# Layer with attention, recurrence, convolution, memory attention and squared-ReLU feed-forward network

A Trainium2 kernel in Tile, and a series of changes to it. Each change is traced through the code, then its result is given.

The kernel keeps 1088 token columns transposed, features on partitions, and works on them in two groups of 512 and 576 columns (`GR`). Most fp32 products are three FP32R matmuls on high and low halves made by `split`, accumulated in PSUM and evacuated by the Vector or Scalar engine. The first half projects the inputs and runs the attention, recurrent and convolution lanes into `mix_d`; the second half adds the output projection and memory attention to the residual tiles `xT`. The up projection runs 16 units of a two-by-two block scheme with seven products, on operand forms `hb`, five of which `forms` writes, and its hidden rows go through `hid_d` to the down projection. Semaphores are derived from the traced reads and writes, and tiles share the slots of their tags: 16 for "ap", 16 for "xt", 12 for "aq" and 4 for "tm".

## The inputs

The reference program's inputs, by name, type and shape:

~~~text
x_prompt: float32 [1, 1024, 1024]
x_sample: float32 [1, 64, 1024]
mem_prompt: float32 [1, 256, 1024]
cache_conv: float32 [1, 1, 30, 256]
cache_fox_k: float32 [1, 1, 512, 4, 64]
cache_fox_v: float32 [1, 1, 512, 4, 64]
cache_fox_logf: float32 [1, 1, 512, 4]
state_hgrn: float32 [1, 1, 4, 64, 64]
cache_sb_k: float32 [1, 1, 512, 4, 64]
cache_sb_v: float32 [1, 1, 512, 4, 64]
cache_mem_k: float32 [1, 1, 256, 4, 256]
cache_mem_v: float32 [1, 1, 256, 4, 256]
norm_mix: float32 [1, 1024]
w_in: float32 [1, 1024, 3076]
b_fox_f: float32 [1, 4]
conv_w: float32 [1, 31, 256]
conv_b: float32 [1, 256]
conv_ln_g: float32 [1, 256]
conv_ln_b: float32 [1, 256]
hgrn_lb: float32 [1, 256]
hgrn_norm: float32 [1, 64]
w_out: float32 [1, 1024, 1024]
norm_mem: float32 [1, 1024]
w_mq: float32 [1, 1024, 1024]
w_mk: float32 [1, 1024, 1024]
w_mv: float32 [1, 1024, 1024]
w_mo: float32 [1, 1024, 1024]
norm_ffn: float32 [1, 1024]
w_up: float32 [1, 1024, 4096]
w_down: float32 [1, 4096, 1024]
norm_final: float32 [1024]
~~~

## The kernel

This version passes the check below. Parts that the changes do not touch are left out, as marked.

~~~python
from contextlib import ExitStack
import concourse.bass as bass
import concourse.tile as tile
from concourse import mybir
from concourse._compat import with_exitstack
from concourse.masks import make_identity
F32 = mybir.dt.float32
F32R = mybir.dt.float32r
BF16 = mybir.dt.bfloat16
U8 = mybir.dt.uint8
AF = mybir.ActivationFunctionType
ALU = mybir.AluOpType
PSUM = bass.MemoryType.PSUM
DRAM = bass.MemoryType.DRAM
P = 128
D = 1024
KD = D // P
SP = 1024
SS = 64
T = SP + SS
PAST = 512
G = 256
H = 4
HD = 64
CW = 31
NMEM = 256
DFF = 4096
EPS = 1e-6
NEG = -2.0 ** 100
C_CVA, C_CVG, C_FQ, C_FK, C_FV, C_FF = 0, 256, 512, 768, 1024, 1280
C_HQ, C_HF, C_HI, C_HG = 1284, 1540, 1796, 2052
C_SQ, C_SK, C_SV = 2308, 2564, 2820
P_COST = 18.0
PROJ_ORDER = "sb0 h0 sb1 ff cv fox0 h1 fox1 kv".split()
PR_PROJ, PR_ATT, PR_HGRN, PR_CONV, PR_MM, PR_END = (i * 10 ** 6 for i in (1, 2, 3, 4, 5, 10))
class Need:
    def __init__(self, key):
        self.key = key
@with_exitstack
def kernel_body(ctx: ExitStack, tc: tile.TileContext, *args):
# ... lines 41 to 50 left out
    w_up, w_down = w_up[0], w_down[0]
    def rows(ap):
        return ap[0, 0].rearrange("t h d -> t (h d)")
    def mm(out, lhsT, rhs, start, stop, **kw):
        nc.tensor.matmul(out, lhsT=lhsT, rhs=rhs, start=start, stop=stop, **kw)
    def act(out, in_, func, **kw):
        nc.scalar.activation(out=out, in_=in_, func=func, **kw)
    V, Q = nc.vector, nc.gpsimd
    nc.scalar.preload_act_table_set("natural_log_exp_and_others")
    const = ctx.enter_context(tc.tile_pool(name="const", bufs=1))
    ident = const.tile([P, P], F32, name="ident")
    make_identity(nc, ident)
    ident_bf = const.tile([P, P], BF16, name="ident_bf")
    V.tensor_copy(out=ident_bf, in_=ident)
    ones = const.tile([P, P], F32, name="ones")
    V.memset(ones, 1.0)
    ones_b = const.tile([P, P], F32, name="ones_b")
# ... lines 68 to 70 left out
    def causal(name, strict):
        m = const.tile([P, P], BF16, name=name)
        Q.memset(m, 0.0)
        Q.affine_select(out=m, in_=m, compare_op=ALU.is_ge, fill=NEG, base=-1 if strict else 0,
                        pattern=[[-1, P]], channel_multiplier=1)
        m2 = const.tile([P, SS], BF16, name=name + "2")
        Q.memset(m2, 0.0)
        for o in (0, 64):
            Q.affine_select(out=m2[o:o + 64], in_=m2[o:o + 64], compare_op=ALU.is_ge, fill=NEG,
                            base=-1 if strict else 0, pattern=[[-1, SS]], channel_multiplier=1)
        return m, m2
# ... lines 82 to 84 left out
    LEVELS = (64, 32, 16, 8, 4, 2, 1)
    for m in LEVELS[1:]:
        nb = 64 // m
        f = const.tile([P, nb], F32, name=f"lf{m}", tag="lvlf", bufs=1)
# ... lines 89 to 93 left out
        u = const.tile([P, nb], U8, name=f"lu{m}")
        Q.tensor_copy(out=u, in_=f)
        lvl[m] = u
    def gain(src, name, queue=Q):
        t = const.tile([P, KD], F32, name=name)
        queue.dma_start(out=t, in_=src.rearrange("(k p) -> p k", p=P))
        return t
# ... lines 101 to 103 left out
    cvec = const.tile([P, 3, 2], F32, name="cvec")
    for j, v in enumerate((conv_b, conv_ln_g, conv_ln_b)):
        Q.dma_start(out=cvec[:, j, :], in_=v[0].rearrange("(k p) -> p k", p=P))
    hnorm = const.tile([P, 1], F32, name="hnorm")
    for o in (0, 64):
        Q.dma_start(out=hnorm[o:o + 64], in_=hgrn_norm[0].rearrange("(p o) -> p o", o=1))
    bff = const.tile([4, 1], F32, name="bff")
    Q.dma_start(out=bff, in_=b_fox_f[0].rearrange("(p o) -> p o", o=1))
    def rstd_chain(pool, n, mean_sq, tag, scale=1.0, parts=P, out=None, tiles=None):
# ... lines 113 to 116 left out
        else:
            v, y, t = (out if c == "y" and out is not None else pool.tile([P, n], F32, name="rs" + c, **g)[:parts]
# ... lines 119 to 126 left out
    def softplus_tail(out, z):
        act(out, z, AF.Abs)
        act(out, out, AF.Exp, scale=-1.0)
        act(out, out, AF.Ln, bias=1.0)
    def sigmoid(out, z):
        softplus_tail(out, z)
        V.scalar_tensor_tensor(out=out, in0=z, scalar=0.0, in1=out, op0=ALU.min, op1=ALU.subtract)
        act(out, out, AF.Exp)
    def split(hi, lo, src):
        act(hi, src, AF.Copy)
        V.tensor_tensor(out=lo, in0=src, in1=hi.bitcast(F32), op=ALU.subtract)
    wp = ctx.enter_context(tc.tile_pool(name="wp", bufs=2))
    early = {}
    def fetch_w(src, r0, kt, c0, cols=P):
        raw = wp.tile([P, KD, P], F32, name="wr", tag="wr")[:, :kt, :cols]
        nc.sync.dma_start(out=raw, in_=src[r0:r0 + kt * P, c0:c0 + cols].rearrange("(k p) c -> p k c", p=P))
        return raw
    def load_w(src, r0, kt, c0, dst=None):
        raw = early.pop(c0) if src is w_in and c0 in early else fetch_w(src, r0, kt, c0)
        hi, lo = dst or (wp.tile([P, KD, P], F32R, name=nm, tag=nm) for nm in ("wh", "wl"))
        split(hi[:, :kt], lo[:, :kt], raw)
        return hi, lo
    def mm3(ps, w, a, kt=KD, group=0):
        prio = tc.cur_priority
        for k in range(kt):
            ah, al = a(k)
            mm(ps, w[0][:, k], ah, k == 0, False)
            if group:
                tc.cur_priority = 5 * k
            mm(ps, w[0][:, k], al, False, False)
            mm(ps, w[1][:, k], ah, False, k == kt - 1)
            if group and k % group == group - 1:
                tc.cur_priority = prio
    dram = ctx.enter_context(tc.tile_pool(name="dram", bufs=1, space=DRAM))
    xT_d = dram.tile([P, KD, T], F32, name="xT_d")
    pj_d = dram.tile([12, P, T], F32, name="pj_d")
    mkT_d = dram.tile([KD, P, NMEM], F32, name="mkT_d")
    mix_d = dram.tile([KD, P, T], F32, name="mix_d")
    x2_d = dram.tile([KD, P, T], F32, name="x2_d")
    hid_d = dram.tile([DFF // P, P, T], F32, name="hid_d")
    rms_d = dram.tile([P, 576], F32, name="rms_d")
    TT = [(i * P, P) for i in range(SP // P)] + [(SP, SS)]
    CH = [(0, 512), (512, 256), (768, 320)]
    GR = ((0, 512, [(0, 512)]), (512, 576, [(0, 320), (320, 256)]))
    pools = [ctx.enter_context(tc.tile_pool(name="ap", bufs=16))]
    mx = ExitStack()
    hx_ = mx.enter_context(tc.tile_pool(name="hx", bufs=16))
    def pair(which):
        return [pools[which].tile([P, 576], F32R, name="ap", tag="ap") for _ in range(2)]
    def pair0():
        return [hx_.tile([P, 512], F32R, name="hx", tag="hx") for _ in range(2)]
    hx = [[pair0() for _ in range(KD)], [pair(0) for _ in range(KD)]]
    def h_at(k, t0, n):
        g = 0 if t0 < 512 else 1
        t0 -= GR[g][0]
        return hx[g][k][0][:, t0:t0 + n], hx[g][k][1][:, t0:t0 + n]
    ps_mm = mx.enter_context(tc.tile_pool(name="ps_mm", bufs=2, space=PSUM))
    att = mx.enter_context(tc.tile_pool(name="att", bufs=2))
    wk = mx.enter_context(tc.tile_pool(name="wk", bufs=2))
    rb = wk.tile([P, T], F32, name="rb", tag="rb", bufs=1)
    with ExitStack() as pa:
        xa = pa.enter_context(tc.tile_pool(name="xa", bufs=1))
        ps_a = pa.enter_context(tc.tile_pool(name="ps_a", bufs=4, space=PSUM))
        ss = xa.tile([P, 9], F32, name="ss")
        V.memset(ss, 0.0)
        junk = att.tile([P, 2, D], BF16, name="junk", tag="vn")
        xt = []
        for i, (t0, n) in enumerate(TT):
            xt.append((att.tile([P, T], F32, name=f"xt{i}", tag=("vn", "qT")[i - 7])[:, :D] if i >= 7 else
                       xa.tile([P, D], F32, name=f"xt{i}")))
# ... lines 197 to 200 left out
        def stats(c0, cn, tiles):
# ... lines 202 to 209 left out
            pr = ps_a.tile([P, 512], F32, name="pr", tag="pr", bufs=1)
            for j, i in enumerate(tiles):
                n = TT[i][1]
                dg = xa.tile([P, P], F32, name="dg", tag="dg", bufs=2)
# ... lines 214 to 216 left out
        for c0, cn in CH:
            tiles = [i for i, (t0, n) in enumerate(TT) if c0 <= t0 < c0 + cn]
            for k in range(KD):
                px = ps_a.tile([P, 512], F32, name="px", tag="px")
# ... lines 221 to 227 left out
                xs = xa.tile([P, 512], F32, name="xs", tag="xs", bufs=4)
# ... lines 229 to 234 left out
    ps_zl = mx.enter_context(tc.tile_pool(name="ps_zl", bufs=1, space=PSUM))
    ps_zs = mx.enter_context(tc.tile_pool(name="ps_zs", bufs=1, space=PSUM))
    ps_tr = mx.enter_context(tc.tile_pool(name="ps_tr", bufs=1, space=PSUM))
    ps_hg = mx.enter_context(tc.tile_pool(name="ps_hg", bufs=1, space=PSUM))
    ps_cv = mx.enter_context(tc.tile_pool(name="ps_cv", bufs=1, space=PSUM))
    hc = mx.enter_context(tc.tile_pool(name="hc", bufs=1))
    flip = [0]
    def evac(out, in_):
        flip[0] = (flip[0] + 1) % 4
        if flip[0]:
            act(out, in_, AF.Copy)
        else:
            V.tensor_copy(out=out, in_=in_)
    pending = [None, 0]
    def flush():
        if pending[0]:
            pending[0]()
        pending[0] = None
    def project(c0, sink, src=w_in, moving=h_at, chunks=CH):
        together([(c0, sink)], src, moving, chunks)
    def products(work):
        ps = ps_mm.tile([P, 512], F32, name="pm", tag="mm")
        prio, tc.cur_priority = tc.cur_priority, PR_MM + pending[1]
        work(ps)
        pending[1] += 24
        tc.cur_priority = prio
        return ps
    def hand_over(later):
        if pending[0]:
            pending[0]()
        pending[0] = later
    def together(parts, src=w_in, moving=h_at, chunks=CH):
        ws = [load_w(src, 0, KD, c0) for c0, _ in parts]
        for j, (t0, n) in enumerate(chunks):
            for w, (_, sink) in zip(ws, parts):
                ps = products(lambda ps: mm3(ps[:, :n], w, lambda k: moving(k, t0, n), group=4))
                hand_over(sink(ps[:, :n], j))
    def project_narrow(c0, cols, sink):
        w = fetch_w(w_in, 0, KD, c0, cols)
        for j, (t0, n) in enumerate(CH):
            def work(ps):
                for part in range(2):
                    for k in range(KD):
                        c = 32 * (k % 4)
                        mm(ps[c:c + cols, :n], w[:, k], h_at(k, t0, n)[part].bitcast(F32), part == 0 and k < 4,
                           part == 1 and k >= 4)
            ps = products(work)
            hand_over(sink(ps[:, :n], j))
    def natural(src, j, out_p, out_s, cs, keep=None):
        t0, n = CH[j]
        i0, nf = t0 // P, n // P
        ps = ps_mm.tile([P, 4, P], F32, name="pn", tag="mm")
# ... lines 287 to 289 left out
        d = keep[:, i0:i0 + (n + P - 1) // P] if keep is not None else wk.tile([P, 4, P], F32, name="nat", tag="nat")
# ... lines 291 to 295 left out
    def memory_kv():
        mT = [pair0() for _ in range(KD)]
        for i in range(2):
            mt = wp.tile([P, KD, P], F32, name="mt", tag="wr")
            nc.sync.dma_start(out=mt, in_=mem_prompt[i * P:(i + 1) * P].rearrange("p (k c) -> p k c", k=KD))
            for kb in range(2):
                ps = ps_mm.tile([P, 4, P], F32, name="psmt", tag="mm")
# ... lines 303 to 306 left out
        def memory(k, t0, n):
            return mT[k][0][:, :n], mT[k][1][:, :n]
        def sink(out, m, is_k):
            def run(ps, j):
                s = wk.tile([P, 512], F32, name="mkvT", tag="st")
# ... lines 312 to 314 left out
                def later():
                    pn = ps_mm.tile([P, 4, P], F32, name="pn", tag="mm")
                    for i in range(2):
                        nc.tensor.transpose(pn[:, i], s[:, i * P:(i + 1) * P], ident)
                    d = wk.tile([P, 4, P], F32, name="mnat", tag="nat")
                    act(d[:, :2], pn[:, :2], AF.Copy)
                    nc.sync.dma_start(out=rows(out).rearrange("(i p) c -> p i c", p=P)[:, :, m * P:(m + 1) * P],
                                      in_=d[:, :2])
# ... lines 323 to 329 left out
    def spill(slot):
        def sink(ps, j):
            t0, n = CH[j]
            s = wk.tile([P, 512], F32, name="sp", tag="st")
            V.tensor_tensor(out=s[:, :n], in0=ps, in1=rb[:, t0:t0 + n], op=ALU.mult)
            nc.sync.dma_start(out=pj_d[slot][:, t0:t0 + n], in_=s[:, :n])
        return sink
# ... lines 337 to 339 left out
    def project_qkv(kind, hp, cq, ck, cv, cache_k, cache_v, outs):
        cs = slice(hp * P, (hp + 1) * P)
        qT = att.tile([P, T], F32, name="qT", tag="qT")
        kT = att.tile([P, T], F32, name="kT", tag="kT", bufs=1)
        vn = att.tile([P, 9, P], F32, name="vn", tag="vn")
        def sink_q(ps, j):
            t0, n = CH[j]
            V.scalar_tensor_tensor(out=qT[:, t0:t0 + n], in0=ps, scalar=HD ** -0.5, in1=rb[:, t0:t0 + n],
                                   op0=ALU.mult, op1=ALU.mult)
        def sink_k(ps, j):
            t0, n = CH[j]
            V.tensor_tensor(out=kT[:, t0:t0 + n], in0=ps, in1=rb[:, t0:t0 + n], op=ALU.mult)
            return lambda: natural(kT[:, t0:t0 + n], j, outs[0], outs[1], cs)
        def sink_v(ps, j):
            t0, n = CH[j]
            s = wk.tile([P, 512], F32, name="vT", tag="st")
            V.tensor_tensor(out=s[:, :n], in0=ps, in1=rb[:, t0:t0 + n], op=ALU.mult)
            return lambda: natural(s, j, outs[2], outs[3], cs, keep=vn)
# ... lines 358 to 371 left out
    def score_buf(name):
        turn[0] = (turn[0] + 1) % 3
        return wk.tile([P, 1024], F32, name=name, tag=f"wb{turn[0]}", bufs=1)
    def halves(t):
        return t[:, :PAST], t[:, PAST:]
    def caches(hp, cache_k, cache_v):
        cs = slice(hp * P, (hp + 1) * P)
        kn, vc = (t.rearrange("p (i c) -> p i c", i=4) for t in halves(score_buf("kv")))
        kc = halves(wk.tile([P, 1024], F32R, name="kc", tag="wt"))
        nc.sync.dma_start(out=vc, in_=rows(cache_v)[:, cs].rearrange("(i p) c -> p i c", p=P))
        nc.sync.dma_start(out=kn, in_=rows(cache_k)[:, cs].rearrange("(i p) c -> p i c", p=P))
        ps = ps_tr.tile([P, 4, P], F32, name="pc", tag="tr")
        for j in range(4):
            nc.tensor.transpose(ps[:, j], kn[:, j], ident)
        split(*kc, ps.rearrange("p j t -> p (j t)"))
        return kc, vc
    def sb_chain(z, n):
        a = score_buf("sba")
        Q.memset(a[:, n - 1:n], 0.0)
        v, z1 = a[:, :n - 1], z[:, :n - 1]
        softplus_tail(v, z1)
        V.scalar_tensor_tensor(out=v, in0=z1, scalar=0.0, in1=v, op0=ALU.min, op1=ALU.subtract)
        V.tensor_tensor_scan(out=v[:, ::-1], data0=z[:, n - 1:0:-1], data1=v[:, ::-1], initial=-NEG,
                             op0=ALU.add, op1=ALU.subtract)
        act(v, v, AF.Exp, scale=-1.0)
        return a[:, :n]
    def fox_chain(z, n):
        mxv = wk.tile([P, 2], F32, name="fm", tag="fm", bufs=4)
        V.tensor_reduce(out=mxv[:, 0:1], in_=z, axis=mybir.AxisListType.X, op=ALU.max, negate=True)
        p = score_buf("fp")[:, :n]
        act(p, z, AF.Exp, bias=mxv[:, 0:1], accum_out=mxv[:, 1:2])
        V.reciprocal(out=mxv[:, 1:2], in_=mxv[:, 1:2])
        act(p, p, AF.Copy, scale=mxv[:, 1:2])
        return p
    def key_T(p, n):
        aT = wk.tile([P, 8, P], F32, name="aT", tag="wt")
        nj = (n + P - 1) // P
        for jb in range(0, nj, 4):
            je = min(nj, jb + 4)
            ps = ps_tr.tile([P, 4, P], F32, name="pt", tag="tr")
# ... lines 412 to 421 left out
    def score_tile(n, h2):
        if n > 512 or h2:
            return ps_zl.tile([P, 1024], F32, name="z", tag="zl")
        return ps_zs.tile([P, 512], F32, name="z", tag="zs")
    def attend(hp, kind, mask, chain, cache_k, cache_v, mix_slot):
        qT, kT, vn = tiles[kind, hp]
        k = [att.tile([P, T], F32R, name=nm, tag=nm, bufs=1) for nm in ("kh", "kl")]
# ... lines 429 to 432 left out
        for i in range(8):
            n = P * (i + 1)
            zs, aTs = [None, None], []
            q = [wk.tile([P, P], F32R, name=nm, tag=nm, bufs=1) for nm in ("qh", "ql")]
# ... lines 437 to 460 left out
            pv = ps_tr.tile([P, P], F32, name="pv", tag="tr")
# ... lines 462 to 464 left out
            o = wk.tile([P, P], F32, name="o", tag="o")
# ... lines 466 to 483 left out
        pv = ps_tr.tile([P, P], F32, name="pvs", tag="tr")
# ... lines 485 to 488 left out
        o = wk.tile([P, P], F32, name="os", tag="o")
# ... lines 490 to 493 left out
    lfn = wk.tile([P, 9, 4], F32, name="lfn", tag="lfn", bufs=1)
    ckx = wk.tile([P, SP + PAST + SS], BF16, name="ckx", tag="ckx", bufs=1)
    neg1 = const.tile([P, 4, P], BF16, name="neg1")
    Q.memset(neg1, 0.0)
    Q.memset(ckx, 0.0)
    neg2 = const.tile([P, 2, P], BF16, name="neg2")
# ... lines 500 to 503 left out
    qbd = const.tile([P, 2, P], F32R, name="qbd")
    Q.memset(qbd.bitcast(F32), 0.0)
    def ck_sum(src, n, d0):
        c = wk.tile([4, 512], F32, name="cks_", tag="nat")
        V.tensor_tensor_scan(out=c[:, :n], data0=src, data1=src, initial=prev[0] if prev[0] is not None else 0.0,
                             op0=ALU.add, op1=ALU.bypass)
        prev[0] = wk.tile([4, 1], F32, name="ckl", tag="ckl")
        V.tensor_copy(out=prev[0], in_=c[:, n - 1:n])
        for c0 in range(0, n, 256):
            w = min(256, n - c0)
            cc = c[:, c0:c0 + w]
            part = wk.tile([4, 3, 256], BF16, name="ckp", tag="ckp", bufs=1)
            for i in range(3):
                V.tensor_copy(out=part[:, i, :w], in_=cc)
                if i < 2:
# ... lines 519 to 521 left out
    def ck_cache():
        prev[0] = None
        lc = wk.tile([P, 4, 4], F32, name="lc", tag="lc", bufs=1)
        nc.sync.dma_start(out=lc, in_=cache_fox_logf[0, 0].rearrange("(i p) h -> p i h", p=P))
        ps = ps_cv.tile([P, 4, P], F32, name="plc", tag="cv")
        for j in range(4):
            nc.tensor.transpose(ps[:4, j], lc[:, j], ident)
        lf = wk.tile([4, PAST], F32, name="lfc", tag="nat")
        V.tensor_copy(out=lf.rearrange("p (a b) -> p a b", a=4), in_=ps[:4])
        ck_sum(lf, PAST, SP)
    def sink_f(ps, j):
        t0, n = CH[j]
        fz = wk.tile([4, 512], F32, name="fz", tag="nat")[:, :n]
        fl = wk.tile([4, 512], F32, name="fl", tag="st")[:, :n]
        act(fz, ps[0:4], AF.Copy)
        for i in range(1, 4):
            V.tensor_tensor(out=fz, in0=ps[32 * i:32 * i + 4], in1=fz, op=ALU.add)
        V.tensor_tensor(out=fz, in0=fz, in1=rb[0:4, t0:t0 + n], op=ALU.mult)
        act(fz, fz, AF.Identity, bias=bff)
        softplus_tail(fl, fz)
        V.scalar_tensor_tensor(out=fl, in0=fz, scalar=0.0, in1=fl, op0=ALU.min, op1=ALU.subtract)
        def later():
            pl = ps_cv.tile([P, 4, 4], F32, name="plf", tag="cv")
# ... lines 545 to 559 left out
        def plain(*slots):
            for slot, c0 in slots:
                project(c0, spill(slot))
                done.add(slot)
                yield 1
        sb = (C_SQ, C_SK, C_SV, cache_sb_k, cache_sb_v, (sk_p, sk_s, sv_p, sv_s))
        fox = (C_FQ, C_FK, C_FV, cache_fox_k, cache_fox_v, (fk_p, fk_s, fv_p, fv_s))
        def ff():
            project_narrow(C_FF, 4, sink_f)
            yield 1
# ... lines 570 to 600 left out
    HW = CW - 1
    CN = 288
    def ct_(name, tag, n=CN):
        return hc.tile([P, n], F32, name=name, tag=tag)
    cw = hc.tile([CW, G], F32, name="cw", tag="cy0")
    nc.sync.dma_start(out=cw, in_=conv_w[0])
    cwT = const.tile([P, 2, CW], F32, name="cwT")
    hist = hc.tile([HW, G], F32, name="hist", tag="cy1")
    nc.sync.dma_start(out=hist, in_=cache_conv[0, 0])
    ps = ps_cv.tile([P, 4, 64], F32, name="pcw", tag="cv")
# ... lines 611 to 614 left out
    hT = const.tile([P, 2, HW], F32, name="hT")
    V.tensor_copy(out=hT, in_=ps[:, 2:4, :HW])
    def lane_conv():
        tails = [None, None]
        for t0, n in [(t, min(CN, SP - t)) for t in range(0, SP, CN)] + [(SP, SS)]:
            last = t0 + n >= SP
            ys, exts = [], []
            for ct in range(2):
# ... lines 623 to 636 left out
                if not last:
                    tails[ct] = hc.tile([P, HW], F32, name=f"tl{ct}", tag=f"tl{ct}", bufs=2)
# ... lines 639 to 649 left out
            if last:
                ps = ps_cv.tile([P, G], F32, name="pco", tag="cv")
# ... lines 652 to 656 left out
            pm = ps_cv.tile([P, 512], F32, name="pme", tag="cv")
# ... lines 658 to 664 left out
            pv2 = ps_cv.tile([P, 512], F32, name="pva", tag="cv")
# ... lines 666 to 677 left out
    CX = 384
    def ht(name, tag=None, bufs=None):
        return hc.tile([P, CX], F32, name=name, tag=tag or name, **({"bufs": bufs} if bufs else {}))
    KZ = 2
    ky = [hc.tile([P, CX], F32, name=f"ky{i}") for i in range(KZ)]
    qz = [hc.tile([P, 2, CX], F32, name=f"qz{i}") for i in range(KZ)]
    sc = hc.tile([P, 4, 2, P], F32, name="hsc")
    for tz in ky + qz + [sc]:
        Q.memset(tz, 0.0)
    def lane_hgrn():
        state = {}
        step = 0
        for hp, (t0, n) in [(hp, c) for hp in range(2) for c in ((0, 384), (384, 384), (768, 320))]:
# ... lines 691 to 710 left out
            def nat(src, name):
                d = hc.tile([P, 3, P], F32, name=name, tag=name)
                ps = ps_hg.tile([P, 3, P], F32, name="ph" + name, tag="hg")
                for g, (g0, gn) in enumerate(groups):
                    nc.tensor.transpose(ps[:gn, g], src[:, g0:g0 + gn], ident)
                evac(d[:, :nf], ps[:, :nf])
                if tail:
                    Q.memset(d[SS:, nf], 0.0)
                    evac(d[:SS, nf], ps[:SS, nf])
                return d
# ... lines 721 to 740 left out
            pz = ps_hg.tile([P, 3, 2, 64], F32, name="pz64", tag="hg")
# ... lines 742 to 744 left out
            for two in ((32, 16), (8, 4), (2, 1)):
                pz = ps_hg.tile([P, 2, 3, 2, 32], F32, name="pz", tag="hg")
# ... lines 747 to 769 left out
            pd = ps_hg.tile([P, 512], F32, name="pd", tag="hg")
# ... lines 771 to 783 left out
            for gi, (g0, gn) in enumerate(groups):
                if gn == SS:
                    s0 = hc.tile([P, HD], F32, name="s0", tag="s0", bufs=2)
# ... lines 787 to 789 left out
                po = ps_hg.tile([P, P], F32, name="po", tag="hg")
# ... lines 791 to 796 left out
                pst = ps_hg.tile([P, HD], F32, name="pst", tag="hg")
# ... lines 798 to 800 left out
                s1 = hc.tile([P, HD], F32, name=f"s1{hp}", tag=f"st{hp}", bufs=2)
# ... lines 802 to 814 left out
            pm = ps_hg.tile([P, 512], F32, name="phm", tag="hg")
# ... lines 816 to 827 left out
        def __init__(self, steps, rate, prio):
            self.steps, self.rate, self.prio, self.t, self.need = steps, rate, prio, 0.0, None
        def ready(self):
            return self.need is None or self.need in done
# ... lines 832 to 850 left out
    tc.cur_priority = PR_END
    def split_mix(k, src, t0, n, which):
        nc.sync.dma_start(out=src, in_=mix_d[k][:, t0:t0 + n])
        pr = pair(which)
        split(pr[0][:, :n], pr[1][:, :n], src)
        return pr
    n = GR[0][1]
    stage = [att.tile([P, 2 * n], F32, name="mix", tag=tag, bufs=b) for tag, b in (("qT", 2), ("kT", 1), ("vn", 2))]
    stage = [t[:, i * n:(i + 1) * n] for t in stage for i in range(2)]
    stage += [wk.tile([P, n], F32, name="mix", tag="st") for _ in range(2)]
    mix = [[split_mix(k, stage[k], 0, n, 0) for k in range(KD)]]
    mx.close()
    units = {tag: ctx.enter_context(tc.tile_pool(name=tag + "2", bufs=n))
             for tag, n in (("ap", 16), ("xt", 16), ("aq", 12), ("tm", 4))}
    pools.append(units["ap"])
    def unit(tag, dt=F32):
        return units[tag].tile([P, 576], dt, name=tag, tag=tag)
    xw = [[unit("xt") for k in range(KD)] for g in range(2)]
    xT = [[xw[g][k][:, :n] for k in range(KD)] for g, (t0, n, _) in enumerate(GR)]
    def pair2():
        return [unit("aq", F32R) for _ in range(2)]
    def wide():
        return unit("aq")
    def add_square(g, k, s2, tile):
        n = GR[g][1]
        sq = tile
        act(sq[:, :n], xT[g][k], AF.Square)
        if not s2:
            return sq
        V.tensor_tensor(out=s2[:, :n], in0=s2[:, :n], in1=sq[:, :n], op=ALU.add)
        return s2
    def rms_stats(g, psum, tag, tiles=None, keep=False, s2=None):
        if not s2:
            for k in range(KD):
                s2 = add_square(g, k, s2, wide())
        rr = unit("tm")
        for c0, cn in GR[g][2]:
            ps = psum.tile([P, 512], F32, name="pr", tag=tag)
            mm(ps[:, :cn], ones, s2[:, c0:c0 + cn], True, True)
            v, t = tiles or (unit("tm"), unit("tm"))
            rstd_chain(None, cn, ps[:, :cn], "xxx", scale=1.0 / D, out=rr[:, c0:c0 + cn], tiles=(v, t))
            if keep:
                V.tensor_tensor(out=t[:, :cn], in0=v[:, :cn], in1=rr[:, c0:c0 + cn], op=ALU.mult)
                nc.sync.dma_start(out=rms_d[:, c0:c0 + cn], in_=t[:, :cn])
        return rr
    def normed(g, k, gains, rr, c0, cn, out=None):
        hf = unit("tm") if out is None else out
        V.scalar_tensor_tensor(out=hf[:, :cn], in0=xT[g][k][:, c0:c0 + cn], scalar=gains[:, k:k + 1],
                               in1=rr[:, c0:c0 + cn], op0=ALU.mult, op1=ALU.mult)
        return hf
    def rms_apply(g, gains, rr, which, over=False):
        dst = [pair(which) for _ in range(KD)]
        for c0, cn in GR[g][2]:
            for k in range(KD):
                hf = normed(g, k, gains, rr, c0, cn, xT[g][k] if over else None)
                split(dst[k][0][:, c0:c0 + cn], dst[k][1][:, c0:c0 + cn], hf[:, :cn])
        return dst
    def dense_add(g, src, r0, kt, a, psum, ahead=None, store=False, after=None):
        t0, n, _ = GR[g]
        for m in (0, 4, 1, 5, 2, 6, 3, 7) if after else range(KD):
            w = load_w(src, r0, kt, m * P)
            if ahead:
                ahead(m)
            for c0, cn in GR[g][2]:
                ps = psum.tile([P, 512], F32, name="pa", tag="mm")
                mm3(ps[:, :cn], w, lambda k: (a[k][0][:, c0:c0 + cn], a[k][1][:, c0:c0 + cn]), kt)
                xs = xT[g][m][:, c0:c0 + cn]
                V.tensor_tensor(out=xs, in0=xs, in1=ps[:, :cn], op=ALU.add)
            if store:
                nc.sync.dma_start(out=x2_d[m][:, t0:t0 + n], in_=xT[g][m])
            if after:
                after(m)
    pm1 = ExitStack()
    ps1 = pm1.enter_context(tc.tile_pool(name="ps1", bufs=3, space=PSUM))
    with ExitStack() as pm_:
        mw = pm_.enter_context(tc.tile_pool(name="mw", bufs=1))
        ps2 = pm_.enter_context(tc.tile_pool(name="ps2", bufs=2, space=PSUM))
        ps3 = pm_.enter_context(tc.tile_pool(name="ps3", bufs=1, space=PSUM))
        ps4 = pm_.enter_context(tc.tile_pool(name="ps4", bufs=2, space=PSUM))
        def mem_kv(h, sample):
            kr = mw.tile([P, 2, G], F32, name="kr", tag="kr")
            vr = mw.tile([P, 2, G], F32, name="vr", tag="vr")
            vsrc = cache_mem_v if sample else mv_p
            nc.sync.dma_start(out=vr, in_=vsrc[0, 0, :, h, :].rearrange("(i p) d -> p i d", p=P))
            if sample:
                nc.sync.dma_start(out=kr, in_=cache_mem_k[0, 0, :, h, :].rearrange("(i p) d -> p i d", p=P))
                ps = ps3.tile([P, 2, 2, P], F32, name="pkt", tag="tr")
# ... lines 938 to 944 left out
            kh = mw.tile([P, 2, G], F32R, name="kh", tag="kh", bufs=2)
            kl = mw.tile([P, 2, G], F32R, name="kl", tag="kl", bufs=2)
            split(kh, kl, kT)
            vh = mw.tile([P, 2, G], F32R, name="vh", tag="vh", bufs=2)
            vl = mw.tile([P, 2, G], F32R, name="vl", tag="vl", bufs=2)
            split(vh, vl, vr)
            return kh, kl, vh, vl
        def mem_block(qp, op, kv, c0, n):
            kh, kl, vh, vl = kv
            pT = [mw.tile([P, 2, 512], F32R, name=f"pT{s}", tag=f"pT{s}") for s in range(2)]
            for i in range(0, n, P):
                w = min(P, n - i)
                ts = slice(c0 + i, c0 + i + w)
                ps = ps2.tile([P, G], F32, name="pms", tag="sc")
# ... lines 959 to 963 left out
                sv = mw.tile([P, 2], F32, name="msv", tag="msv", bufs=4)
                V.reduce_max(out=sv[:w, 0:1], in_=ps[:w], axis=mybir.AxisListType.X)
                V.tensor_scalar(out=sv[:w, 0:1], in0=sv[:w, 0:1], scalar1=-1.0, scalar2=None, op0=ALU.mult)
                p = mw.tile([P, G], F32, name="mp", tag="mp", bufs=2)
# ... lines 968 to 970 left out
                pt = ps3.tile([P, 2, P], F32, name="pmt", tag="tr")
# ... lines 972 to 974 left out
            for d in range(2):
                po = ps4.tile([P, 512], F32, name="pmo", tag="po")
# ... lines 977 to 982 left out
        LATER = 10 ** 5
        def load_x(g, k):
            t0, n, _ = GR[g]
            nc.sync.dma_start(out=xT[g][k], in_=xT_d[:, k, t0:t0 + n])
        def mem_q(g, h, h2):
            qp = [pair2(), pair2()]
            for d in range(2):
                w = load_w(w_mq, 0, KD, (2 * h + d) * P)
                for c0, cn in GR[g][2]:
                    ps = ps1.tile([P, 512], F32, name="pq", tag="mm")
                    tc.cur_priority += LATER
                    mm3(ps[:, :cn], w, lambda k: (h2[k][0][:, c0:c0 + cn], h2[k][1][:, c0:c0 + cn]), group=4)
                    tc.cur_priority -= LATER
                    qf = mw.tile([P, 512], F32, name="qf", tag="qf")
                    act(qf[:, :cn], ps[:, :cn], AF.Copy, scale=1.0 / 16.0)
                    split(qp[d][0][:, c0:c0 + cn], qp[d][1][:, c0:c0 + cn], qf[:, :cn])
            return qp
        def mem_att(g, h, qp):
            op = [pair(1), pair(1)]
            mem_block(qp, op, mem_kv(h, False), 0, 512)
            if g:
                mem_block(qp, op, mem_kv(h, True), 512, 64)
            return op
        def ahead(m):
            load_x(0, m)
            if m == 1:
                t0, n, _ = GR[1]
                mix.append([split_mix(k, wide()[:, :n], t0, n, 1) for k in range(KD)])
        dense_add(0, w_out, 0, KD, mix[0], ps1, ahead)
        h2 = rms_apply(0, g_mem, rms_stats(0, ps2, "sc"), 0)
        dense_add(1, w_out, 0, KD, mix[1], ps1, lambda m: load_x(1, m))
        for g in range(2):
            rr = rms_stats(1 - g, ps2, "sc", keep=g == 0)
            qp, om = {0: mem_q(g, 0, h2)}, []
            for h in range(H):
                if h < H - 1:
                    qp[h + 1] = mem_q(g, h + 1, h2)
                om += mem_att(g, h, qp.pop(h))
            HALF = KD // 2
            dense_add(g, w_mo, 0, HALF, om[:HALF], ps1)
            if g == 0:
                rm1, h2 = rr, rms_apply(1, g_mem, rr, 0)
                dense_add(g, w_mo, HALF * P, KD - HALF, om[HALF:], ps1, store=True)
            else:
                h3 = rms_apply(0, g_ffn, rr, 0, over=True)
    N1, N2, HN = 512, 576, 288
    NU = DFF // (2 * P)
    B11, T1, B21, T2, B22, T3, T4 = range(7)
    WIDTH = {B11: N1, B21: N1, T4: N1, T1: N2, T2: N2, B22: N2, T3: N2}
    fz_ctx = ExitStack()
    fz = fz_ctx.enter_context(tc.tile_pool(name="fz", bufs=12))
    def bank():
        return psm.tile([P, 512], F32, name="pw", tag="w", bufs=2)
    def banks():
        return psm.tile([P, 2, 512], F32, name="pz", tag="z", bufs=3)
    def halves(t):
        return t.rearrange("p (j n) -> p j n", j=2)
    def mul(ps, w, b, start, cols):
        for k, (bh, bl) in enumerate(b):
            last = k == len(b) - 1
            mm(ps, w[0][:, k], bh[:, cols], start and k == 0, False, skip_group_check=not start)
            mm(ps, w[0][:, k], bl[:, cols], False, False, skip_group_check=not start)
            mm(ps, w[1][:, k], bh[:, cols], False, last, skip_group_check=not start)
    def mul2(ps, w, b, start, n=N2):
        mul(ps[:, 0, :HN], w, b, start, slice(0, HN))
        mul(ps[:, 1, :n - HN], w, b, start, slice(HN, n))
    t1s = [fz.tile([P, N2], F32, name=f"t1_{i}", bufs=1) for i in range(2)]
    late = [lambda: unit("aq", F32R)] * 12 + [lambda: fz.tile([P, N2], F32R, name="fz", tag="fz")] * 12
    hb = {B11: h3[:4], B21: h3[4:]}
    for f in (T2, T1, B22):
        hb[f] = [[late.pop(0)() for _ in range(2)] for k in range(4)]
    for f in (T3, T4):
        hb[f] = [[unit("xt" if k else "ap", F32R) for _ in range(2)] for k in range(4)]
    sums2 = []
    def forms(m):
        if m == 0:
            sums2.append(add_square(1, 0, None, t1s[0]))
        else:
            add_square(1, m, t1s[0], t1s[1])
        if m < 4:
            return
        k = m - 4
        (h11, h12), (h21, h22) = ((xw[0][i], xw[1][i]) for i in (k, k + 4))
        for i in (k, k + 4):
            normed(1, i, g_ffn, rm1, 0, N2, xw[1][i])
        V.tensor_tensor(out=h11[:, :N1], in0=h12[:, :N1], in1=h11[:, :N1], op=ALU.subtract)
        act(h11[:, N1:], h12[:, N1:], AF.Copy)
        split(*hb[T1][k], h11)
        V.tensor_tensor(out=h12, in0=h22, in1=h12, op=ALU.subtract)
        split(*hb[B22][k], h22)
        V.tensor_tensor(out=h22, in0=h22, in1=h11, op=ALU.subtract)
        split(*hb[T2][k], h22)
        split(*hb[T3][k], h12)
        V.tensor_tensor(out=h21[:, :N1], in0=h21[:, :N1], in1=h22[:, :N1], op=ALU.subtract)
        split(hb[T4][k][0][:, :N1], hb[T4][k][1][:, :N1], h21[:, :N1])
    dense_add(1, w_mo, HALF * P, KD - HALF, om[HALF:], ps1, store=True, after=forms)
    pm1.close()
    psm = ctx.enter_context(tc.tile_pool(name="psm", bufs=2, space=PSUM))
    q = rms_stats(1, psm, "w", t1s, s2=sums2[0])
    nc.sync.dma_start(out=t1s[0], in_=rms_d)
    V.tensor_tensor(out=q, in0=q, in1=t1s[0], op=ALU.mult)
    for t in t1s:
        Q.memset(t[:, N1:], 0.0)
    def wform(src):
        pr = [unit("ap", F32R)[:, :4 * P].rearrange("p (k c) -> p k c", k=4) for _ in range(2)]
        split(*pr, src)
        return pr
    def sums(a11, a12, a21, a22, s1, eng):
        eng.tensor_tensor(out=s1, in0=a21, in1=a22, op=ALU.add)
        eng.tensor_tensor(out=a21, in0=a11, in1=a21, op=ALU.subtract)
        eng.tensor_tensor(out=a11, in0=s1, in1=a11, op=ALU.subtract)
        eng.tensor_tensor(out=a12, in0=a12, in1=a11, op=ALU.subtract)
    def square(out, c, scale=None):
        if scale is None:
            act(out, c, AF.Relu)
        else:
            V.scalar_tensor_tensor(out=out, in0=c, scalar=0.0, in1=scale, op0=ALU.max, op1=ALU.mult)
        act(out, out, AF.Square)
    def plus(out, a, b, eng=V):
        eng.tensor_tensor(out=out, in0=a, in1=b, op=ALU.add)
    for i in range(NU):
        r1 = fetch_w(w_up, 0, KD, 2 * i * P)
        r2 = fetch_w(w_up, 0, KD, (2 * i + 1) * P)
        pa, pb = ([wp.tile([P, KD, P], F32R, name=nm, tag=nm) for nm in ("wh", "wl")] for _ in range(2))
        split(*pa, r1)
        s1 = fz.tile([P, 4, P], F32, name="s1", tag="s1", bufs=1)
        sums(r1[:, :4], r1[:, 4:], r2[:, :4], r2[:, 4:], s1, V)
        S2, S1 = wform(r1[:, :4]), wform(s1)
        S3 = wform(r2[:, :4])
        S4, A22 = [t[:, :4] for t in pb], [t[:, 4:] for t in pb]
        split(*S4, r1[:, 4:])
        split(*A22, r2[:, 4:])
        t1 = t1s[i % 2]
        W, Z, X = bank(), banks(), banks()
        mul(W, [t[:, :4] for t in pa], hb[B11], True, slice(0, N1))
        act(t1[:, :N1], W, AF.Copy)
        mul2(Z, S2, hb[T2], True)
        c12 = unit("ap")
        plus(halves(c12), halves(t1), Z[:, :, :HN])
        mul2(X, S1, hb[T1], True)
        c22 = unit("ap")
        plus(halves(c22), halves(t1), X[:, :, :HN])
        mul(W, [t[:, 4:] for t in pa], hb[B21], False, slice(0, N1))
        c11 = unit("xt")
        square(c11[:, :N1], W)
        mul2(Z, S3, hb[T3], False)
        plus(halves(c22), halves(c22), Z[:, :, :HN])
        square(c22, c22, q)
        mul2(X, S4, hb[B22], False)
        plus(halves(c12), halves(c12), X[:, :, :HN])
        square(c12, c12, q)
        mul2(Z, A22, hb[T4], False, N1)
        c21 = unit("xt")
        plus(c21[:, :HN], t1[:, :HN], Z[:, 0, :HN])
        plus(c21[:, HN:N1], t1[:, HN:N1], Z[:, 1, :N1 - HN])
        square(c21[:, :N1], c21[:, :N1])
        for m, g, t in ((0, 0, c11), (0, 1, c12), (1, 0, c21), (1, 1, c22)):
            t0, n, _ = GR[g]
            nc.sync.dma_start(out=hid_d[2 * i + m][:, t0:t0 + n], in_=t[:, :n])
    fz_ctx.close()
    fs = ctx.enter_context(tc.tile_pool(name="fs", bufs=2))
    NF = 4
    NC = DFF // (NF * P)
    xT = [[unit("xt")[:, :n] for k in range(KD)] for g, (t0, n, _) in enumerate(GR)]
    def hidden(c):
        hid = []
        for m in range(NF):
            prs = []
            for g, (t0, n, _) in enumerate(GR):
                raw = unit("aq")[:, :n]
                nc.sync.dma_start(out=raw, in_=hid_d[NF * c + m][:, t0:t0 + n])
                pr = [t[:, :n] for t in pair(c % 2)]
                split(*pr, raw)
                prs.append(pr)
            hid.append(prs)
        return hid
    def down_w(c, j, dst):
        raw = wp.tile([P, KD, P], F32, name="wr", tag="wr")
        nc.sync.dma_start(out=raw.rearrange("p (k m) c -> p k (m c)", m=2),
                          in_=w_down[NF * c * P:NF * (c + 1) * P, 2 * j * P:2 * (j + 1) * P].rearrange(
                              "(k p) c -> p k c", p=P))
        if dst:
            for m in range(2):
                split(*dst[m], raw[:, m::2])
            return dst
        hi, lo = (wp.tile([P, KD, P], F32R, name=nm, tag=nm) for nm in ("wh", "wl"))
        split(hi, lo, raw)
        return [(hi[:, m::2], lo[:, m::2]) for m in range(2)]
    gf = [fs.tile([P, 512], F32, name=f"gf{i}", bufs=1) for i in range(2)]
    for i in range(2):
        nc.sync.dma_start(out=gf[i], in_=norm_final[i * 512:(i + 1) * 512].partition_broadcast(P))
    def finish(g, c0, n):
        for i in range(0, n, P):
# ... lines 1176 to 1178 left out
            ss = fs.tile([P, 2], F32, name="fss", tag="fss")
# ... lines 1180 to 1223 left out
_INS = ['x_prompt', 'x_sample', 'mem_prompt', 'cache_conv', 'cache_fox_k', 'cache_fox_v', 'cache_fox_logf',
# ... lines 1225 to 1227 left out
_KV = (1, 1, SP, H, HD)
_KVS = (1, 1, SS, H, HD)
_OUTS = [(1, SP, D), (1, SS, D), (1, 1, CW - 1, G), _KV, _KV, (1, 1, SP, H), (1, 1, H, HD, HD), _KV, _KV,
         (1, 1, NMEM, 4, 256), (1, 1, NMEM, 4, 256),
         (1, 1, CW - 1, G), _KVS, _KVS, (1, 1, SS, H), (1, 1, H, HD, HD), _KVS, _KVS]
def kernel(**inputs):
# ... lines 1234 to 1240 left out
    for name in _INS:
        a = _np.ascontiguousarray(inputs[name])
        arrays[f"in_{name}_dram"] = a
        args.append(nc.dram_tensor(f"in_{name}_dram", a.shape, _mybir.dt.from_np(a.dtype), kind="ExternalInput").ap())
    for i, shape in enumerate(_OUTS):
        args.append(nc.dram_tensor(f"out_{i}_dram", shape, _mybir.dt.float32, kind="ExternalOutput").ap())
# ... lines 1247 to 1251 left out
~~~

## The check

Each version is built for the chip and then run in the instruction-level simulator with its race detector on. The run must end, and the outputs must be finite and agree with the reference within bounds. A version can fail by a data race (a PSUM bank conflict among them), a semaphore race, a deadlock, NaN or inf, wrong values, a read of memory that it has not written, or a refusal by the build. The simulator fills memory that was never written with NaN and refuses most reads of bytes that still belong to an earlier tile. Tile gives a tile its slot at its first write; tiles of one tag take their slots in the order in which the code first writes them, while other ready work may be reordered; a deadlock over slots is found when the kernel is built.

## Change 1, to the kernel above

~~~diff
--- before.py
+++ after.py
@@ -146,15 +146,16 @@
         hi, lo = dst or (wp.tile([P, KD, P], F32R, name=nm, tag=nm) for nm in ("wh", "wl"))
         split(hi[:, :kt], lo[:, :kt], raw)
         return hi, lo
-    def mm3(ps, w, a, kt=KD, group=0):
+    def mm3(ps, w, a, kt=KD, group=0, order=None):
         prio = tc.cur_priority
-        for k in range(kt):
+        order = order or range(kt)
+        for k in order:
             ah, al = a(k)
-            mm(ps, w[0][:, k], ah, k == 0, False)
+            mm(ps, w[0][:, k], ah, k == order[0], False)
             if group:
                 tc.cur_priority = 5 * k
             mm(ps, w[0][:, k], al, False, False)
-            mm(ps, w[1][:, k], ah, False, k == kt - 1)
+            mm(ps, w[1][:, k], ah, False, k == order[-1])
             if group and k % group == group - 1:
                 tc.cur_priority = prio
     dram = ctx.enter_context(tc.tile_pool(name="dram", bufs=1, space=DRAM))
@@ -905,7 +906,7 @@
                 hf = normed(g, k, gains, rr, c0, cn, xT[g][k] if over else None)
                 split(dst[k][0][:, c0:c0 + cn], dst[k][1][:, c0:c0 + cn], hf[:, :cn])
         return dst
-    def dense_add(g, src, r0, kt, a, psum, ahead=None, store=False, after=None):
+    def dense_add(g, src, r0, kt, a, psum, ahead=None, store=False, after=None, order=None):
         t0, n, _ = GR[g]
         for m in (0, 4, 1, 5, 2, 6, 3, 7) if after else range(KD):
             w = load_w(src, r0, kt, m * P)
@@ -913,13 +914,15 @@
                 ahead(m)
             for c0, cn in GR[g][2]:
                 ps = psum.tile([P, 512], F32, name="pa", tag="mm")
-                mm3(ps[:, :cn], w, lambda k: (a[k][0][:, c0:c0 + cn], a[k][1][:, c0:c0 + cn]), kt)
+                mm3(ps[:, :cn], w, lambda k: (a[k][0][:, c0:c0 + cn], a[k][1][:, c0:c0 + cn]), kt, order=order)
                 xs = xT[g][m][:, c0:c0 + cn]
                 V.tensor_tensor(out=xs, in0=xs, in1=ps[:, :cn], op=ALU.add)
             if store:
                 nc.sync.dma_start(out=x2_d[m][:, t0:t0 + n], in_=xT[g][m])
             if after:
+                tc.cur_priority += 600
                 after(m)
+                tc.cur_priority -= 600
     pm1 = ExitStack()
     ps1 = pm1.enter_context(tc.tile_pool(name="ps1", bufs=3, space=PSUM))
     with ExitStack() as pm_:
@@ -1007,10 +1010,11 @@
             load_x(0, m)
             if m == 1:
                 t0, n, _ = GR[1]
-                mix.append([split_mix(k, wide()[:, :n], t0, n, 1) for k in range(KD)])
+                mix.append({k: split_mix(k, wide()[:, :n], t0, n, 1) for k in MIX})
+        MIX = (2, 3, 4, 5, 6, 7, 0, 1)
         dense_add(0, w_out, 0, KD, mix[0], ps1, ahead)
         h2 = rms_apply(0, g_mem, rms_stats(0, ps2, "sc"), 0)
-        dense_add(1, w_out, 0, KD, mix[1], ps1, lambda m: load_x(1, m))
+        dense_add(1, w_out, 0, KD, mix[1], ps1, lambda m: load_x(1, m), order=MIX)
         for g in range(2):
             rr = rms_stats(1 - g, ps2, "sc", keep=g == 0)
             qp, om = {0: mem_q(g, 0, h2)}, []
@@ -1078,9 +1082,7 @@
     dense_add(1, w_mo, HALF * P, KD - HALF, om[HALF:], ps1, store=True, after=forms)
     pm1.close()
     psm = ctx.enter_context(tc.tile_pool(name="psm", bufs=2, space=PSUM))
-    q = rms_stats(1, psm, "w", t1s, s2=sums2[0])
-    nc.sync.dma_start(out=t1s[0], in_=rms_d)
-    V.tensor_tensor(out=q, in0=q, in1=t1s[0], op=ALU.mult)
+    tc.cur_priority += 1200
     for t in t1s:
         Q.memset(t[:, N1:], 0.0)
     def wform(src):
@@ -1116,20 +1118,33 @@
         W, Z, X = bank(), banks(), banks()
         mul(W, [t[:, :4] for t in pa], hb[B11], True, slice(0, N1))
         act(t1[:, :N1], W, AF.Copy)
+        c12, c22 = unit("ap"), unit("ap")
+        if i < 2:
+            mul(W, [t[:, 4:] for t in pa], hb[B21], False, slice(0, N1))
+            Y = banks()
+            mul2(Y, S4, hb[B22], True)
+            plus(halves(c12), halves(t1), Y[:, :, :HN])
         mul2(Z, S2, hb[T2], True)
-        c12 = unit("ap")
-        plus(halves(c12), halves(t1), Z[:, :, :HN])
+        plus(halves(c12), halves(c12 if i < 2 else t1), Z[:, :, :HN])
         mul2(X, S1, hb[T1], True)
-        c22 = unit("ap")
         plus(halves(c22), halves(t1), X[:, :, :HN])
-        mul(W, [t[:, 4:] for t in pa], hb[B21], False, slice(0, N1))
+        if i < 2:
+            plus(halves(c12), halves(c12), X[:, :, :HN])
+        else:
+            mul(W, [t[:, 4:] for t in pa], hb[B21], False, slice(0, N1))
         c11 = unit("xt")
         square(c11[:, :N1], W)
+        if i == 0:
+            q = rms_stats(1, psm, "w", s2=sums2[0])
+            rms = unit("tm")
+            nc.sync.dma_start(out=rms, in_=rms_d)
+            V.tensor_tensor(out=q, in0=q, in1=rms, op=ALU.mult)
         mul2(Z, S3, hb[T3], False)
         plus(halves(c22), halves(c22), Z[:, :, :HN])
         square(c22, c22, q)
-        mul2(X, S4, hb[B22], False)
-        plus(halves(c12), halves(c12), X[:, :, :HN])
+        if i >= 2:
+            mul2(X, S4, hb[B22], False)
+            plus(halves(c12), halves(c12), X[:, :, :HN])
         square(c12, c12, q)
         mul2(Z, A22, hb[T4], False, N1)
         c21 = unit("xt")
~~~

The change reorders the group 1 `mix` loads and products, computes `c12` in another order for the first two units, and moves the `rms_stats` call for `q` into unit 0. Two things are to be checked: whether the four "tm" slots suffice for the tiles of `rms_stats` and `rms`, and whether `t1s[0]` still holds the sum of squares when `rms_stats` reads `sums2[0]`.

Tag "tm" has four slots. `rms_stats` takes `rr` with `v` and `t` for columns 0 to 319, then `v` and `t` for 320 to 575, and `rms` follows. `rm1` is last read by `normed` in `forms(7)`, and each `v` and `t` ends with its own chunk. Only `rr` stays, as `q`, so the slots suffice.

`sums2[0]` is `t1s[0]`. After `forms`, `Q.memset(t[:, N1:], 0.0)` zeroes its columns 512 to 575. In unit 0 `t1 = t1s[i % 2]` is the same tile, and `act(t1[:, :N1], W, AF.Copy)` puts the product with `hb[B11]` over columns 0 to 511. Both are traced before `q = rms_stats(1, psm, "w", s2=sums2[0])`, so the `ones` matmul reads what they wrote.

That product has both signs, and so have its column sums over 128 partitions. A column whose sum, scaled by `1.0 / D`, is negative beyond `EPS` has no real reciprocal root. `rstd_chain` gives NaN on all 128 partitions of such a column, and `q` carries it into the hidden rows.

Verdict: it produces NaN or inf.

Result: the version produced NaN or inf.

~~~text
NonfiniteError: dt.float32@tm_12236_set:[[576, 128], [1, 320]]_acted has 18816 nan elements, 45.9375%
~~~

## Change 2, to the kernel above

~~~diff
--- before.py
+++ after.py
@@ -146,15 +146,16 @@
         hi, lo = dst or (wp.tile([P, KD, P], F32R, name=nm, tag=nm) for nm in ("wh", "wl"))
         split(hi[:, :kt], lo[:, :kt], raw)
         return hi, lo
-    def mm3(ps, w, a, kt=KD, group=0):
+    def mm3(ps, w, a, kt=KD, group=0, order=None):
         prio = tc.cur_priority
-        for k in range(kt):
+        order = order or range(kt)
+        for k in order:
             ah, al = a(k)
-            mm(ps, w[0][:, k], ah, k == 0, False)
+            mm(ps, w[0][:, k], ah, k == order[0], False)
             if group:
                 tc.cur_priority = 5 * k
             mm(ps, w[0][:, k], al, False, False)
-            mm(ps, w[1][:, k], ah, False, k == kt - 1)
+            mm(ps, w[1][:, k], ah, False, k == order[-1])
             if group and k % group == group - 1:
                 tc.cur_priority = prio
     dram = ctx.enter_context(tc.tile_pool(name="dram", bufs=1, space=DRAM))
@@ -905,7 +906,7 @@
                 hf = normed(g, k, gains, rr, c0, cn, xT[g][k] if over else None)
                 split(dst[k][0][:, c0:c0 + cn], dst[k][1][:, c0:c0 + cn], hf[:, :cn])
         return dst
-    def dense_add(g, src, r0, kt, a, psum, ahead=None, store=False, after=None):
+    def dense_add(g, src, r0, kt, a, psum, ahead=None, store=False, after=None, order=None):
         t0, n, _ = GR[g]
         for m in (0, 4, 1, 5, 2, 6, 3, 7) if after else range(KD):
             w = load_w(src, r0, kt, m * P)
@@ -913,13 +914,15 @@
                 ahead(m)
             for c0, cn in GR[g][2]:
                 ps = psum.tile([P, 512], F32, name="pa", tag="mm")
-                mm3(ps[:, :cn], w, lambda k: (a[k][0][:, c0:c0 + cn], a[k][1][:, c0:c0 + cn]), kt)
+                mm3(ps[:, :cn], w, lambda k: (a[k][0][:, c0:c0 + cn], a[k][1][:, c0:c0 + cn]), kt, order=order)
                 xs = xT[g][m][:, c0:c0 + cn]
                 V.tensor_tensor(out=xs, in0=xs, in1=ps[:, :cn], op=ALU.add)
             if store:
                 nc.sync.dma_start(out=x2_d[m][:, t0:t0 + n], in_=xT[g][m])
             if after:
+                tc.cur_priority += 600
                 after(m)
+                tc.cur_priority -= 600
     pm1 = ExitStack()
     ps1 = pm1.enter_context(tc.tile_pool(name="ps1", bufs=3, space=PSUM))
     with ExitStack() as pm_:
@@ -1007,10 +1010,11 @@
             load_x(0, m)
             if m == 1:
                 t0, n, _ = GR[1]
-                mix.append([split_mix(k, wide()[:, :n], t0, n, 1) for k in range(KD)])
+                mix.append({k: split_mix(k, wide()[:, :n], t0, n, 1) for k in MIX})
+        MIX = (2, 3, 4, 5, 6, 7, 0, 1)
         dense_add(0, w_out, 0, KD, mix[0], ps1, ahead)
         h2 = rms_apply(0, g_mem, rms_stats(0, ps2, "sc"), 0)
-        dense_add(1, w_out, 0, KD, mix[1], ps1, lambda m: load_x(1, m))
+        dense_add(1, w_out, 0, KD, mix[1], ps1, lambda m: load_x(1, m), order=MIX)
         for g in range(2):
             rr = rms_stats(1 - g, ps2, "sc", keep=g == 0)
             qp, om = {0: mem_q(g, 0, h2)}, []
@@ -1056,9 +1060,9 @@
     sums2 = []
     def forms(m):
         if m == 0:
-            sums2.append(add_square(1, 0, None, t1s[0]))
+            sums2.append(add_square(1, 0, None, unit("tm")))
         else:
-            add_square(1, m, t1s[0], t1s[1])
+            add_square(1, m, sums2[0], unit("tm"))
         if m < 4:
             return
         k = m - 4
@@ -1078,9 +1082,7 @@
     dense_add(1, w_mo, HALF * P, KD - HALF, om[HALF:], ps1, store=True, after=forms)
     pm1.close()
     psm = ctx.enter_context(tc.tile_pool(name="psm", bufs=2, space=PSUM))
-    q = rms_stats(1, psm, "w", t1s, s2=sums2[0])
-    nc.sync.dma_start(out=t1s[0], in_=rms_d)
-    V.tensor_tensor(out=q, in0=q, in1=t1s[0], op=ALU.mult)
+    tc.cur_priority += 1200
     for t in t1s:
         Q.memset(t[:, N1:], 0.0)
     def wform(src):
@@ -1116,20 +1118,33 @@
         W, Z, X = bank(), banks(), banks()
         mul(W, [t[:, :4] for t in pa], hb[B11], True, slice(0, N1))
         act(t1[:, :N1], W, AF.Copy)
+        c12, c22 = unit("ap"), unit("ap")
+        if i < 2:
+            mul(W, [t[:, 4:] for t in pa], hb[B21], False, slice(0, N1))
+            Y = banks()
+            mul2(Y, S4, hb[B22], True)
+            plus(halves(c12), halves(t1), Y[:, :, :HN])
         mul2(Z, S2, hb[T2], True)
-        c12 = unit("ap")
-        plus(halves(c12), halves(t1), Z[:, :, :HN])
+        plus(halves(c12), halves(c12 if i < 2 else t1), Z[:, :, :HN])
         mul2(X, S1, hb[T1], True)
-        c22 = unit("ap")
         plus(halves(c22), halves(t1), X[:, :, :HN])
-        mul(W, [t[:, 4:] for t in pa], hb[B21], False, slice(0, N1))
+        if i < 2:
+            plus(halves(c12), halves(c12), X[:, :, :HN])
+        else:
+            mul(W, [t[:, 4:] for t in pa], hb[B21], False, slice(0, N1))
         c11 = unit("xt")
         square(c11[:, :N1], W)
+        if i == 0:
+            q = rms_stats(1, psm, "w", s2=sums2[0])
+            rms = unit("tm")
+            nc.sync.dma_start(out=rms, in_=rms_d)
+            V.tensor_tensor(out=q, in0=q, in1=rms, op=ALU.mult)
         mul2(Z, S3, hb[T3], False)
         plus(halves(c22), halves(c22), Z[:, :, :HN])
         square(c22, c22, q)
-        mul2(X, S4, hb[B22], False)
-        plus(halves(c12), halves(c12), X[:, :, :HN])
+        if i >= 2:
+            mul2(X, S4, hb[B22], False)
+            plus(halves(c12), halves(c12), X[:, :, :HN])
         square(c12, c12, q)
         mul2(Z, A22, hb[T4], False, N1)
         c21 = unit("xt")
~~~

The change reorders the group 1 `mix` loads and products, keeps the sum of squares in "tm" tiles, reorders the first two units' products, and computes `q` inside unit 0. Two things are to be checked: whether four "tm" slots cover `rm1`, `sums2[0]`, the temporaries and `rms`, and whether `Y`, `Z` and `X` give `c12` each of its terms once within three "z" slots.

`rm1` holds one "tm" slot until the last `normed` in `forms`, and `sums2[0]` holds a second. Each later square ends with its add into `sums2[0]`, so two slots carry all seven. In unit 0 `rm1` is finished; `q` and `sums2[0]` hold two slots, `v` and `t` for 320 columns the others, and the pair for 256 columns reuses those. `rms` follows when one of them has been read out, so no tile waits for a later one. The copy into `t1` no longer touches the sum, and each square precedes the `normed` over its rows.

In units 0 and 1 the first writes go to `Y`, `Z`, `X`: three tiles, three slots. `c12` gets `t1` plus `Y` (`S4`, `hb[B22]`), then `Z` before `mul2(Z, S3, hb[T3], False)` adds to it, then `X` (`S1`, `hb[T1]`). `if i >= 2:` keeps `S4` out of `X` there; from unit 2 on, `X` brings it once.

For `MIX`, `mm3` starts its group at `order[0]`, 2, and stops at `order[-1]`, 1.

Verdict: it passes the check.

Result: the version passed the check.

## Change 3, on top of change 2

~~~diff
--- before.py
+++ after.py
@@ -516,7 +516,7 @@
             part = wk.tile([4, 3, 256], BF16, name="ckp", tag="ckp", bufs=1)
             for i in range(3):
                 V.tensor_copy(out=part[:, i, :w], in_=cc)
-                if i < 2:
+                if i == 1:
                     V.tensor_tensor(out=cc, in0=cc, in1=part[:, i, :w], op=ALU.subtract)
             for h in range(4):
                 nc.sync.dma_start(out=ckx[32 * h:32 * h + 3, d0 + c0:d0 + c0 + w], in_=part[h:h + 1, :, :w])
@@ -1055,34 +1055,31 @@
     hb = {B11: h3[:4], B21: h3[4:]}
     for f in (T2, T1, B22):
         hb[f] = [[late.pop(0)() for _ in range(2)] for k in range(4)]
-    for f in (T3, T4):
-        hb[f] = [[unit("xt" if k else "ap", F32R) for _ in range(2)] for k in range(4)]
+    b12 = [pair(1) for k in range(4)]
     sums2 = []
-    def forms(m):
+    def second(m):
         if m == 0:
             sums2.append(add_square(1, 0, None, unit("tm")))
         else:
             add_square(1, m, sums2[0], unit("tm"))
-        if m < 4:
-            return
-        k = m - 4
+        normed(1, m, g_ffn, rm1, 0, N2, xw[1][m])
+        split(*(hb[B22][m - 4] if m >= 4 else b12[m]), xw[1][m])
+    def forms(k):
         (h11, h12), (h21, h22) = ((xw[0][i], xw[1][i]) for i in (k, k + 4))
-        for i in (k, k + 4):
-            normed(1, i, g_ffn, rm1, 0, N2, xw[1][i])
         V.tensor_tensor(out=h11[:, :N1], in0=h12[:, :N1], in1=h11[:, :N1], op=ALU.subtract)
         act(h11[:, N1:], h12[:, N1:], AF.Copy)
         split(*hb[T1][k], h11)
         V.tensor_tensor(out=h12, in0=h22, in1=h12, op=ALU.subtract)
-        split(*hb[B22][k], h22)
         V.tensor_tensor(out=h22, in0=h22, in1=h11, op=ALU.subtract)
         split(*hb[T2][k], h22)
         split(*hb[T3][k], h12)
         V.tensor_tensor(out=h21[:, :N1], in0=h21[:, :N1], in1=h22[:, :N1], op=ALU.subtract)
         split(hb[T4][k][0][:, :N1], hb[T4][k][1][:, :N1], h21[:, :N1])
-    dense_add(1, w_mo, HALF * P, KD - HALF, om[HALF:], ps1, store=True, after=forms)
+    dense_add(1, w_mo, HALF * P, KD - HALF, om[HALF:], ps1, store=True, after=second)
     pm1.close()
     psm = ctx.enter_context(tc.tile_pool(name="psm", bufs=2, space=PSUM))
-    tc.cur_priority += 1200
+    for f in (T3, T4):
+        hb[f] = [[unit("xt" if k else "ap", F32R) for _ in range(2)] for k in range(4)]
     for t in t1s:
         Q.memset(t[:, N1:], 0.0)
     def wform(src):
@@ -1102,11 +1099,32 @@
         act(out, out, AF.Square)
     def plus(out, a, b, eng=V):
         eng.tensor_tensor(out=out, in0=a, in1=b, op=ALU.add)
-    for i in range(NU):
+    def store_hidden(i, tiles):
+        for m, g, t in zip((0, 0, 1, 1), (0, 1, 0, 1), tiles):
+            t0, n, _ = GR[g]
+            nc.sync.dma_start(out=hid_d[2 * i + m][:, t0:t0 + n], in_=t[:, :n])
+    ws = [load_w(w_up, 0, KD, m * P) for m in range(2)]
+    tiles = [unit("ap") for _ in range(4)]
+    for m in range(2):
+        W = bank()
+        mul(W, ws[m], hb[B11] + hb[B21], True, slice(0, N1))
+        square(tiles[2 * m][:, :N1], W)
+    q, rms = rms_stats(1, psm, "w", s2=sums2[0]), unit("tm")
+    nc.sync.dma_start(out=rms, in_=rms_d)
+    V.tensor_tensor(out=q, in0=q, in1=rms, op=ALU.mult)
+    for m in range(2):
+        Z = banks()
+        mul2(Z, ws[m], b12 + hb[B22], True)
+        square(halves(tiles[2 * m + 1]), Z[:, :, :HN], halves(q))
+    store_hidden(0, tiles)
+    for i in range(1, NU):
         r1 = fetch_w(w_up, 0, KD, 2 * i * P)
         r2 = fetch_w(w_up, 0, KD, (2 * i + 1) * P)
         pa, pb = ([wp.tile([P, KD, P], F32R, name=nm, tag=nm) for nm in ("wh", "wl")] for _ in range(2))
         split(*pa, r1)
+        if i == 1:
+            for k in range(4):
+                forms(k)
         s1 = fz.tile([P, 4, P], F32, name="s1", tag="s1", bufs=1)
         sums(r1[:, :4], r1[:, 4:], r2[:, :4], r2[:, 4:], s1, V)
         S2, S1 = wform(r1[:, :4]), wform(s1)
@@ -1119,30 +1137,25 @@
         mul(W, [t[:, :4] for t in pa], hb[B11], True, slice(0, N1))
         act(t1[:, :N1], W, AF.Copy)
         c12, c22 = unit("ap"), unit("ap")
-        if i < 2:
+        if i == 1:
             mul(W, [t[:, 4:] for t in pa], hb[B21], False, slice(0, N1))
             Y = banks()
             mul2(Y, S4, hb[B22], True)
             plus(halves(c12), halves(t1), Y[:, :, :HN])
         mul2(Z, S2, hb[T2], True)
-        plus(halves(c12), halves(c12 if i < 2 else t1), Z[:, :, :HN])
+        plus(halves(c12), halves(c12 if i == 1 else t1), Z[:, :, :HN])
         mul2(X, S1, hb[T1], True)
         plus(halves(c22), halves(t1), X[:, :, :HN])
-        if i < 2:
+        if i == 1:
             plus(halves(c12), halves(c12), X[:, :, :HN])
         else:
             mul(W, [t[:, 4:] for t in pa], hb[B21], False, slice(0, N1))
         c11 = unit("xt")
         square(c11[:, :N1], W)
-        if i == 0:
-            q = rms_stats(1, psm, "w", s2=sums2[0])
-            rms = unit("tm")
-            nc.sync.dma_start(out=rms, in_=rms_d)
-            V.tensor_tensor(out=q, in0=q, in1=rms, op=ALU.mult)
         mul2(Z, S3, hb[T3], False)
         plus(halves(c22), halves(c22), Z[:, :, :HN])
         square(c22, c22, q)
-        if i >= 2:
+        if i > 1:
             mul2(X, S4, hb[B22], False)
             plus(halves(c12), halves(c12), X[:, :, :HN])
         square(c12, c12, q)
@@ -1151,9 +1164,7 @@
         plus(c21[:, :HN], t1[:, :HN], Z[:, 0, :HN])
         plus(c21[:, HN:N1], t1[:, HN:N1], Z[:, 1, :N1 - HN])
         square(c21[:, :N1], c21[:, :N1])
-        for m, g, t in ((0, 0, c11), (0, 1, c12), (1, 0, c21), (1, 1, c22)):
-            t0, n, _ = GR[g]
-            nc.sync.dma_start(out=hid_d[2 * i + m][:, t0:t0 + n], in_=t[:, :n])
+        store_hidden(i, (c11, c12, c21, c22))
     fz_ctx.close()
     fs = ctx.enter_context(tc.tile_pool(name="fs", bufs=2))
     NF = 4
~~~

The change computes the first unit with plain products from `b12` and `hb`, delays `forms` to the second unit, and makes `ck_sum` subtract only at `i == 1`. Two things are to be checked: whether the "ap" slots cover `b12`, `tiles`, the `wform` pairs and the "ap" part of `hb` in first-write order, and whether the three slices of `part` add up to the running sum in `cc`.

Tag "ap" of the second pool has 16 slots. `b12` takes eight in `second`, while `om[HALF:]` holds the other eight for the running `dense_add`. After it the four `tiles` follow, 12 in all. Then come `hb[T3][0]` and `hb[T4][0]` with four, six `wform` tiles, `c12` and `c22`. `b12` ends with the second `mul2(Z, ws[m], b12 + hb[B22], True)` and `tiles` with `store_hidden(0, tiles)`, neither of which needs a later "ap" tile. The slots suffice.

In `ck_sum` `cc` holds the running sum s. At i = 0 `part[:, 0]` becomes bf16(s), and `if i == 1:` skips the subtract. At i = 1 `part[:, 1]` is bf16(s) again, and only then does `cc` become s - bf16(s), which `part[:, 2]` rounds. For s = -8 the slices are -8, -8 and 0, adding to -16; the version it starts from gives -8, 0 and 0.

The three slices go to rows `32 * h:32 * h + 3` of `ckx`, for the cached and the new keys. The fox gate's running sum held there is about doubled, so the attention built on it is wrong.

Verdict: it gives wrong values.

Result: the version gave wrong values.

~~~text
output 0 (1, 1024, 1024): relative error 1.003e-02 (under 2e-2 is asked for); farthest at (0, 315, 391): 4.0340142250061035 for 4.700490951538086
output 1 (1, 64, 1024): relative error 4.866e-02 (under 2e-2 is asked for); farthest at (0, 41, 673): 1.8808627128601074 for 5.640243053436279
output 2 (1, 1, 30, 256): relative error 2.825e-06 (under 2e-2 is asked for); farthest at (0, 0, 24, 254): 1.7234611511230469 for 1.7234793901443481
output 3 (1, 1, 1024, 4, 64): relative error 3.970e-07 (under 2e-2 is asked for); farthest at (0, 0, 39, 0, 6): -3.611333131790161 for -3.6113359928131104
output 4 (1, 1, 1024, 4, 64): relative error 3.990e-07 (under 2e-2 is asked for); farthest at (0, 0, 618, 2, 16): -3.1998252868652344 for -3.199828624725342
[cut]
~~~
